# Sixth four-chunk place in the expert weight ring, with the down-projection bias, its combine weights and the final-norm buffers rehoused

A Trainium2 kernel in raw Bass, reviewed for correctness before it was run.

## The reference

~~~python
import math
import jax, jax.numpy as jnp
from jax import lax
import numpy as np
D_MODEL = 1024
BATCH = 1
SEQ = 256
DEPTH = 1
CHUNK = 64
RNN_WIDTH = 1024
RNN_BLOCKS = 16
RNN_BLOCK_DIM = RNN_WIDTH // RNN_BLOCKS
CONV_WIDTH = 4
LRU_C = 8.0
FOX_HEADS = 16
FOX_HEAD_DIM = 64
FOX_WIDTH = FOX_HEADS * FOX_HEAD_DIM
QUERY_BLOCK = 128
N_BRANCHES = 2
IN_COLS = 2 * RNN_WIDTH + 3 * FOX_WIDTH + FOX_HEADS + N_BRANCHES * D_MODEL
N_EXPERTS = 32
TOP_K = 4
D_FF = 1024
SWIGLU_LIMIT = 7.0
SWIGLU_ALPHA = 1.702
RMS_EPS = 1e-6
kernel_name = "hybrid_rglru_fox_moe_block"
def rmsnorm(x, g):
    xf = x.astype(jnp.float32)
    y = xf * lax.rsqrt(jnp.mean(xf * xf, axis=-1, keepdims=True) + RMS_EPS)
    return (y * g.astype(jnp.float32)).astype(x.dtype)
def causal_depthwise_conv(x, w, b):
    c = x.shape[-1]
    y = lax.conv_general_dilated(
        x, w[:, None, :].astype(x.dtype), window_strides=(1,),
        padding=[(CONV_WIDTH - 1, 0)],
        dimension_numbers=("NWC", "WIO", "NWC"), feature_group_count=c)
    return y + b.astype(x.dtype)
def _lin_combine(left, right):
    a_l, b_l = left
    a_r, b_r = right
    return a_l * a_r, a_r * b_l + b_r
def rg_lru(xc, w_rg, b_rg, w_ig, b_ig, lru_lambda):
    bsz, s, r = xc.shape
    xb = xc.reshape(bsz, s, RNN_BLOCKS, RNN_BLOCK_DIM)
    gate_r = jnp.einsum('bshi,hij->bshj', xb, w_rg).reshape(bsz, s, r) + b_rg
    gate_i = jnp.einsum('bshi,hij->bshj', xb, w_ig).reshape(bsz, s, r) + b_ig
    rt = jax.nn.sigmoid(gate_r.astype(jnp.float32))
    it = jax.nn.sigmoid(gate_i.astype(jnp.float32))
    log_a = -LRU_C * rt * jax.nn.softplus(-lru_lambda.astype(jnp.float32))
    a = jnp.exp(log_a)
    mult = jnp.sqrt(-jnp.expm1(2.0 * log_a))
    bterm = mult * (it * xc.astype(jnp.float32))
    nc = s // CHUNK
    a_c = a.reshape(bsz, nc, CHUNK, r).transpose(1, 0, 2, 3)
    b_c = bterm.reshape(bsz, nc, CHUNK, r).transpose(1, 0, 2, 3)
    def step(h0, ab):
        ac, bc = ab
        acum, bcum = lax.associative_scan(_lin_combine, (ac, bc), axis=1)
        h = acum * h0[:, None, :] + bcum
        return h[:, -1, :], h
    h0 = jnp.zeros((bsz, r), jnp.float32)
    _, hs = lax.scan(step, h0, (a_c, b_c))
    return hs.transpose(1, 0, 2, 3).reshape(bsz, s, r)
def forgetting_attention(q, k, v, cum_logf):
    s = q.shape[2]
    scale = 1.0 / math.sqrt(FOX_HEAD_DIM)
    outs = []
    for i in range(s // QUERY_BLOCK):
        q0 = i * QUERY_BLOCK
        q1 = q0 + QUERY_BLOCK
        logits = jnp.einsum('bhqd,bhkd->bhqk', q[:, :, q0:q1].astype(jnp.float32),
                            k[:, :, :q1].astype(jnp.float32)) * scale
        logits = logits + (cum_logf[:, :, q0:q1, None] - cum_logf[:, :, None, :q1])
        qpos = jnp.arange(q0, q1)[:, None]
        kpos = jnp.arange(q1)[None, :]
        logits = jnp.where(kpos <= qpos, logits, -jnp.inf)
        p = jax.nn.softmax(logits, axis=-1).astype(v.dtype)
        outs.append(jnp.einsum('bhqk,bhkd->bhqd', p, v[:, :, :q1]))
    return jnp.concatenate(outs, axis=2)
def moe_ffn(h, w_router, b_router, w_gate_up, b_gate_up, w_down, b_down):
    bsz, s, d = h.shape
    t = h.reshape(bsz * s, d)
    logits = (t @ w_router).astype(jnp.float32) + b_router.astype(jnp.float32)
    top_v, top_i = lax.top_k(logits, TOP_K)
    top_w = jax.nn.softmax(top_v, axis=-1)
    combine = jnp.sum(jax.nn.one_hot(top_i, N_EXPERTS, dtype=jnp.float32) * top_w[..., None], axis=1)
    combine = combine.astype(h.dtype)
    out = jnp.zeros_like(t)
    for e in range(N_EXPERTS):
        gu = t @ w_gate_up[e] + b_gate_up[e]
        gate = jnp.minimum(gu[:, :D_FF], SWIGLU_LIMIT)
        up = jnp.clip(gu[:, D_FF:], -SWIGLU_LIMIT, SWIGLU_LIMIT)
        glu = gate * jax.nn.sigmoid(SWIGLU_ALPHA * gate)
        y = ((up + 1.0) * glu) @ w_down[e] + b_down[e]
        out = out + combine[:, e:e + 1] * y
    return out.reshape(bsz, s, d)
def setup_inputs(seed: int = 0) -> dict:
    key = jax.random.key(seed)
    ks = jax.random.split(key, 24)
    f32 = jnp.float32
    nrm = lambda k, shape, scale: jax.random.normal(k, shape, f32) * scale
    u = jax.random.uniform(ks[9], (RNN_WIDTH,), f32, 0.9, 0.999)
    sig_l = u ** (1.0 / LRU_C)
    lru_lambda = jnp.log(sig_l) - jnp.log1p(-sig_l)
    return {
        "x": nrm(ks[0], (BATCH, SEQ, D_MODEL), 1.0),
        "g_mix": 1.0 + nrm(ks[1], (D_MODEL,), 0.02),
        "w_in": nrm(ks[2], (D_MODEL, IN_COLS), D_MODEL ** -0.5),
        "conv_w": nrm(ks[3], (CONV_WIDTH, RNN_WIDTH), CONV_WIDTH ** -0.5),
        "conv_b": nrm(ks[4], (RNN_WIDTH,), 0.01),
        "w_rg": nrm(ks[5], (RNN_BLOCKS, RNN_BLOCK_DIM, RNN_BLOCK_DIM), RNN_BLOCK_DIM ** -0.5),
        "b_rg": nrm(ks[6], (RNN_WIDTH,), 0.01),
        "w_ig": nrm(ks[7], (RNN_BLOCKS, RNN_BLOCK_DIM, RNN_BLOCK_DIM), RNN_BLOCK_DIM ** -0.5),
        "b_ig": nrm(ks[8], (RNN_WIDTH,), 0.01),
        "lru_lambda": lru_lambda,
        "b_f": 2.0 + nrm(ks[10], (FOX_HEADS,), 0.1),
        "w_lru_out": nrm(ks[11], (RNN_WIDTH, D_MODEL), RNN_WIDTH ** -0.5),
        "w_fox_out": nrm(ks[12], (FOX_WIDTH, D_MODEL), FOX_WIDTH ** -0.5),
        "w_o": nrm(ks[13], (D_MODEL, D_MODEL), D_MODEL ** -0.5),
        "g_ffn": 1.0 + nrm(ks[14], (D_MODEL,), 0.02),
        "w_router": nrm(ks[15], (D_MODEL, N_EXPERTS), D_MODEL ** -0.5),
        "b_router": nrm(ks[16], (N_EXPERTS,), 0.01),
        "w_gate_up": nrm(ks[17], (N_EXPERTS, D_MODEL, 2 * D_FF), D_MODEL ** -0.5),
        "b_gate_up": nrm(ks[18], (N_EXPERTS, 2 * D_FF), 0.01),
        "w_down": nrm(ks[19], (N_EXPERTS, D_FF, D_MODEL), D_FF ** -0.5),
        "b_down": nrm(ks[20], (N_EXPERTS, D_MODEL), 0.01),
        "g_final": 1.0 + nrm(ks[21], (D_MODEL,), 0.02),
    }
def reference(x, g_mix, w_in, conv_w, conv_b, w_rg, b_rg, w_ig, b_ig, lru_lambda, b_f,
              w_lru_out, w_fox_out, w_o, g_ffn, w_router, b_router, w_gate_up, b_gate_up,
              w_down, b_down, g_final):
    bsz, s, _ = x.shape
    for _layer in range(DEPTH):
        h = rmsnorm(x, g_mix)
        proj = h @ w_in
        o = 0
        lru_x = proj[..., o:o + RNN_WIDTH]; o += RNN_WIDTH
        lru_gate = proj[..., o:o + RNN_WIDTH]; o += RNN_WIDTH
        q = proj[..., o:o + FOX_WIDTH]; o += FOX_WIDTH
        k = proj[..., o:o + FOX_WIDTH]; o += FOX_WIDTH
        v = proj[..., o:o + FOX_WIDTH]; o += FOX_WIDTH
        f_logit = proj[..., o:o + FOX_HEADS]; o += FOX_HEADS
        gate_lru = proj[..., o:o + D_MODEL]; o += D_MODEL
        gate_fox = proj[..., o:o + D_MODEL]
        xc = causal_depthwise_conv(lru_x, conv_w, conv_b)
        hr = rg_lru(xc, w_rg, b_rg, w_ig, b_ig, lru_lambda)
        y_lru = (hr * jax.nn.gelu(lru_gate.astype(jnp.float32), approximate=True)).astype(x.dtype)
        to_heads = lambda z: z.reshape(bsz, s, FOX_HEADS, FOX_HEAD_DIM).transpose(0, 2, 1, 3)
        logf = jax.nn.log_sigmoid(f_logit.astype(jnp.float32) + b_f.astype(jnp.float32))
        cum_logf = jnp.cumsum(logf, axis=1).transpose(0, 2, 1)
        attn = forgetting_attention(to_heads(q), to_heads(k), to_heads(v), cum_logf)
        y_fox = attn.transpose(0, 2, 1, 3).reshape(bsz, s, FOX_WIDTH)
        merged = (jax.nn.sigmoid(gate_lru) * (y_lru @ w_lru_out)
                  + jax.nn.sigmoid(gate_fox) * (y_fox @ w_fox_out))
        x = x + merged @ w_o
        x = x + moe_ffn(rmsnorm(x, g_ffn), w_router, b_router, w_gate_up, b_gate_up, w_down, b_down)
    return rmsnorm(x, g_final)
_drawn_inputs = setup_inputs
def setup_inputs(seed=0):
    import zlib
    import numpy as np
    out = dict(_drawn_inputs(seed))
    spreads = {}
    factors = {'b_rg': 26.616, 'b_ig': 25.74, 'b_gate_up': 8.0, 'b_down': 8.0, 'g_final': 20.972}
    for name, (base, spread) in spreads.items():
        noise = np.random.default_rng([zlib.crc32(name.encode()), seed]).standard_normal(out[name].shape)
        drawn = base * np.exp(spread * noise) if base else spread * noise
        out[name] = __import__('jax').numpy.asarray(drawn.astype(out[name].dtype))
    for name, factor in factors.items():
        out[name] = (out[name] * factor).astype(out[name].dtype)
    return out
~~~

## The kernel before

This version passed the check below.

Parts that the change does not touch are left out, as marked.

~~~python
import math
from contextlib import ExitStack
import numpy as np
import concourse.bass as bass
from concourse import mybir
F32 = mybir.dt.float32
F32R = mybir.dt.float32r
I32 = mybir.dt.int32
ALU = mybir.AluOpType
ACT = mybir.ActivationFunctionType
AX = mybir.AxisListType
P = 128
S, D = 256, 1024
TT = S // P
KT = D // P
HEADS, HD = 16, 64
N_EXP, TOP_K, FF = 32, 4, 1024
CONV = 4
RMS_EPS = 1e-6
LRU_C = 8.0
LIMIT, ALPHA = 7.0, 1.702
MASKED = -1e30
BIG = 3.0e38
CC = 256
CHUNK = 2048
MIX_RING = 5
SLOTS = 64
ROUNDS = S // SLOTS
PAIRS = N_EXP // 2
GU_CHUNKS, DN_CHUNKS = KT, KT // 2
EXP_CHUNKS = GU_CHUNKS + DN_CHUNKS
ALL_CHUNKS = N_EXP * EXP_CHUNKS
C_LRU, C_K, C_Q, C_V, C_LG, C_GL, C_GF, C_WL, C_WF, C_WO = (4 * i for i in range(10))
MIX_CHUNKS = 40
W_IN_COL = {C_LRU: 0, C_K: 3072, C_Q: 2048, C_V: 4096, C_LG: 1024, C_GL: 5136, C_GF: 6160}
F_COL = 5120
assert MIX_CHUNKS % MIX_RING == 0
def together(e0):
    return [(e, c) for lo, hi in ((0, GU_CHUNKS), (GU_CHUNKS, EXP_CHUNKS)) for e in (e0, e0 + 1) for c in range(lo, hi)]
ORDER = together(0) + [(e, c) for e in range(2, N_EXP - 2) for c in range(EXP_CHUNKS)] + together(N_EXP - 2)
PLACE = {ec: q for q, ec in enumerate(ORDER)}
SCRATCH = 1024
N_PLACES = 24
PAIR_AT = [0, 2, 4, 6, 8, 10, 20, 22, 12, 14, 16, 18]
SINGLES = 12
QUAD_AT = [0, 4, 8, 20, 12]
FIRST = [p + i for p in PAIR_AT for i in range(2)]
COMB_AT = 16
QUAD_FROM, QUAD_TO = EXP_CHUNKS * 8, EXP_CHUNKS * (N_EXP - 4)
def plan():
    loads = [(h, 1, FIRST[h % N_PLACES]) for h in range(N_PLACES + SINGLES)]
    for turn, h in enumerate(range(N_PLACES + SINGLES, QUAD_FROM, 2)):
        loads.append((h, 2, PAIR_AT[(turn + SINGLES // 2) % len(PAIR_AT)]))
    for turn, h in enumerate(range(QUAD_FROM, ALL_CHUNKS, 4)):
        p = QUAD_AT[turn % len(QUAD_AT)]
        if h < QUAD_TO:
            loads.append((h, 4, p))
        elif h < ALL_CHUNKS - 2 * DN_CHUNKS:
            loads += [(h, 2, p), (h + 2, 2, p + 2)]
        else:
            loads += [(h + m, 1, p + m) for m in range(4)]
    return loads
LOADS = plan()
BY_HALVES = range(N_PLACES - 4, N_PLACES)
AFTER, COUNT, LOAD_OF, PLACE_OF, TOTAL = [], [], {}, {}, [0] * N_PLACES
_last = {}
for _i, (_h, _n, _p) in enumerate(LOADS):
    AFTER.append(max((_last.get(_p + _m, -1) for _m in range(_n))))
    TOTAL[_p] += 2 if _i in BY_HALVES else 1
    COUNT.append(TOTAL[_p])
    for _m in range(_n):
        _last[_p + _m] = _h + _m
        LOAD_OF[_h + _m], PLACE_OF[_h + _m] = _i, _p + _m
EARLY = {12: 0, 14: 1, 16: 2, 18: 3, 20: 4, 22: 5, 24: 6, 29: 7, 33: 8, 36: 9, 37: 10, 38: 11}
IDLE_PLACES = range(16, 20)
LAST_USE = max(h for h, p in PLACE_OF.items() if p in IDLE_PLACES)
BDN_LOAD = next(i for i, (h, _, _) in enumerate(LOADS) if h >= 12 * EXP_CHUNKS)
NVEC = 72
V_GMIX, V_CONVW, V_CONVB, V_BRG, V_BIG, V_LAM, V_GFFN = 0, 8, 40, 48, 56, 64, 72
def hybrid_block(nc, x, g_mix, w_in, conv_w, conv_b, w_rg, b_rg, w_ig, b_ig, lru_lambda, b_f,
                 w_lru_out, w_fox_out, w_o, g_ffn, w_router, b_router, w_gate_up, b_gate_up,
                 w_down, b_down, g_final, out):
    ctx = ExitStack()
    with ctx:
        def sb(name, shape, dt=F32):
            return ctx.enter_context(nc.sbuf_tensor(name, shape, dt))
        def bank(name):
            return ctx.enter_context(nc.psum_tensor(name, [P, 512], F32))
        def sem(name):
            return ctx.enter_context(nc.semaphore(name))
        def alias(name, shape, dt, at):
            return nc.alloc_sbuf_tensor_at(name, shape, dt, offset=at)
        BUF = 4 * CHUNK
        PADDED = 4 * KT * (S + CONV - 1)
# ... lines 95 to 97 left out
        def take(n=BUF):
            at = where[0]
            where[0] += n
            return at
        def room(name, n):
            sb(name, [P, n // 4])
            return nc.sbuf_base - n
# ... lines 105 to 119 left out
        XC = alias("XC", [P, KT, S], F32, xc_at)
        r_at, i_at = at["r"], at["i"]
        R = alias("R", [P, KT, S], F32, r_at)
        I = alias("I", [P, KT, S], F32, i_at)
        y_hi = alias("y_hi", [P, KT, S], F32R, r_at)
        y_lo = alias("y_lo", [P, KT, S], F32R, i_at)
        LG = alias("LG", [P, KT, S], F32, lg_at)
        Q = alias("Q", [P, KT, S], F32, q_at)
        K = alias("K", [P, KT, S], F32, k_at)
        V = alias("V", [P, TT, D], F32, v_at)
        gl_at = take()
        GL = alias("GL", [P, KT, S], F32, gl_at)
        GF = alias("GF", [P, KT, S], F32, lp_at)
        probs_at = at["att"]
        L = alias("L", [P, 2, 3 * P], F32, probs_at)
        PT = alias("PT", [P, 2, 3 * P], F32, probs_at + 4 * 2 * 3 * P)
        bias_at = room("bias", 4 * 512)
        bias = [alias(f"bias{i}", [P, 3 * P], F32, b) for i, b in enumerate((bias_at, probs_at + 2 * 4 * 2 * 3 * P))]
        decay_rows = nc.dram_tensor("decay_rows", [HEADS, 3 * P], F32, kind="Internal").ap()
# ... lines 139 to 152 left out
        flag_i = sb("flag_i", [1, 1], I32)
        def flat(t):
            return t[:, :, :].rearrange("p a b -> p (a b)")
        gate_w = flat(GL)[:, 0:1024].rearrange("p (j o) -> p j o", j=KT)
# ... lines 157 to 161 left out
        mult = flat(lru_pad)[:, 0:2048].rearrange("p (j s) -> p j s", j=KT)
        xs = flat(K).rearrange("p (t d) -> p t d", t=TT)
        a_sq = flat(GL)[:, 0:2048].rearrange("p (j s) -> p j s", j=KT)
        mg = XC
        tmp = GL[:, 0:2, :]
        x2 = alias("x2", [P, TT, D], F32, hh_at)
        def as_read(t):
            return t.rearrange("q t (m i n) -> q t m i n", m=2, i=4)
        assert [place_at[p] for p in FIRST] == [at[n] for n in (
            "spare", "spare2", "spare3", "spare4", "spare5", "spare6", "spare7", "lg", "k", "v", "q", "att",
            "mix0", "hl", "mix1", "lp",
            "xc", "mix2", "mix3", "whi0", "r", "i", "whi1", "mix4")]
        slot = [alias(f"slot{i}", [P, CHUNK], F32, p) for i, p in enumerate(place_at)]
        pairs = {i: alias(f"pair{i}", [P, 2 * CHUNK], F32, place_at[i]) for i in sorted({p for _, n, p in LOADS if n == 2})}
        quads = {i: alias(f"quad{i}", [P, 4 * CHUNK], F32, place_at[i]) for i in QUAD_AT}
        spill = 0
        yo = slot[IDLE_PLACES[1]].rearrange("p (t d) -> p t d", t=TT)
        h2T_tail = alias("h2T_tail", [P, 2, S], F32, gl_at + 4 * 512)
        def strips(c):
            return as_read(x2)[:, :, c // 2, :, c % 2 * 64:c % 2 * 64 + 64]
        def h2T_at(k):
            return x_sb[:, k % 2, k // 2 * S:(k // 2 + 1) * S] if k < KT - 2 else h2T_tail[:, k % 2, :]
        bgu = alias("bgu", [P, 512], F32, bias_at)
        bdn = slot[IDLE_PLACES[2]][0:N_EXP, 0:D]
        combT = slot[IDLE_PLACES[2]][0:N_EXP, D:D + S]
        gfin_b = slot[IDLE_PLACES[0]][:, 0:D]
        junk = [slot[IDLE_PLACES[0]][:, D:2 * D], yo[:, 1, :]]
        gate = flat(x_sb)[:, 0:512]
        selW = flat(x_sb)[:, 512:1024].rearrange("p (t i n) -> p t i n", t=TT, i=2)
        up = flat(x_sb)[:, 1024:1536]
        actT = gate.rearrange("p (j h s) -> p j h s", h=2, s=SLOTS)
        actT_late = flat(x_sb)[:, 512:1024].rearrange("p (j h s) -> p j h s", h=2, s=SLOTS)
        Y = flat(x_sb)[:, 1536:2048]
        actT_first = Y.rearrange("p (j h s) -> p j h s", h=2, s=SLOTS)
        Y_last = flat(GL)[:, 0:512]
        hg = flat(GL)[:, 0:1024].rearrange("p (k i s) -> p k i s", k=KT, i=2)
        selWT = flat(GL)[:, 1024:1536].rearrange("p (i n) -> p i n", i=2)
        sel = flat(GL)[:, 1536:1792].rearrange("p (t i s) -> p t i s", t=TT, i=2)
        onehot = alias("onehot", [P, 4, SLOTS], F32, wr_at)
        EW = N_EXP + TOP_K
        lg, rep, top8, msk, expw = (sb(n, [P, TT, w]) for n, w in (("lg", EW), ("rep", EW), ("top8", 8), ("msk", N_EXP), ("expw", N_EXP)))
        tri, ones = (alias(n, [P, P], F32, at)[:, :] for n, at in (("tri", gl_at + 4 * 1024), ("ones", gl_at + 4 * (1024 + P))))
        comb = flat(GL)[:, 1920:1920 + TT * N_EXP].rearrange("p (t e) -> p t e", t=TT)
        pos = flat(GL)[:, 1792:1792 + TT * N_EXP].rearrange("p (t e) -> p t e", t=TT)
        sq = [flat(GL)[:, 0:CC], flat(GL)[:, CC:2 * CC]]
        g2 = alias("g2", [2, 4 * P], F32, lg_at)
        gain = vec[:, V_GFFN:V_GFFN + KT].rearrange("p (i m) -> p m i", i=4)
        nothing = stat[:, 68:69]
        pj = [bank("pj0"), bank("pj1")]
        acc_pair = [ctx.enter_context(nc.psum_tensor(n, [P, 1024], F32)) for n in ("s", "pt")]
        ps, (pt, po) = ([both[:, 0:512], both[:, 512:1024]] for both in acc_pair)
        ga, gb = bank("ga"), bank("gb")
        ob = [po, ga]
        gate_banks = [ps, [ga, gb]]
        v_banks = [[pj[0], po], [pj[1], gb]]
        xT_bank = [ps[0], ps[1], pt, po]
# ... lines 218 to 283 left out
        def _(sp):
            for t in range(TT):
                sp.dma_start(x_sb[:, t, :], x[0, t * P:(t + 1) * P, :]).then_inc(x_loaded[t], 16)
            def load_src(e, c, n):
                if c < GU_CHUNKS:
# ... lines 289 to 292 left out
                return rows.rearrange("e (p i) n -> p (e i n)", i=4)[:, i0 * CHUNK:(i0 + n) * CHUNK]
            free_after = {mix_at[i]: (lambda c=MIX_CHUNKS - MIX_RING + i: sp.wait_ge(chunk_done, c + 1)) for i in range(MIX_RING)}
            for name in ("spare", "spare2", "spare3", "spare4", "spare5", "spare6", "spare7"):
                free_after[at[name]] = lambda: None
# ... lines 297 to 303 left out
            free_after[xc_at] = lambda: (sp.wait_ge(m_hi_ready, 5), sp.wait_ge(m_lo_ready, 5))
            free_after[whi_at[0]] = lambda: sp.wait_ge(chunk_done, MIX_CHUNKS - 1)
            def load_expert(load):
                h, n, p = LOADS[load]
# ... lines 308 to 310 left out
                else:
                    sp.wait_ge(chunk_done, MIX_CHUNKS + AFTER[load] + 1)
                to = {1: slot, 2: pairs, 4: quads}[n][p]
                if n < 4 or c < GU_CHUNKS:
# ... lines 315 to 358 left out
            for q in range(4):
                sp.dma_start(bgu[q * N_EXP:(q + 1) * N_EXP, :], b_gate_up[:, q * 512:(q + 1) * 512]).then_inc(late_loaded, 16)
            for load in range(len(EARLY) + 1, BY_HALVES[0]):
                load_expert(load)
            for part in range(2):
                if part == 0:
                    sp.wait_ge(half_chunk, 3)
                else:
                    sp.wait_ge(chunk_done, MIX_CHUNKS)
                for load in BY_HALVES:
                    h, _, p = LOADS[load]
                    cols = slice(part * CHUNK // 2, (part + 1) * CHUNK // 2)
                    sp.dma_start(slot[p][:, cols], load_src(*ORDER[h], 1)[:, cols]).then_inc(loaded[p], 16)
            for load in range(BY_HALVES[-1] + 1, len(LOADS) - 1):
                if load == BDN_LOAD:
                    sp.wait_ge(chunk_done, MIX_CHUNKS + LAST_USE + 1)
                    sp.dma_start(bdn, b_down[:, :]).then_inc(late_loaded, 16)
                load_expert(load)
            h, _, p = LOADS[-1]
            sp.wait_ge(chunk_done, MIX_CHUNKS + AFTER[-1] + 1)
            for part, landed in enumerate((loaded[p], end_loaded)):
                cols = slice(part * CHUNK // 2, (part + 1) * CHUNK // 2)
                sp.dma_start(slot[p][:, cols], load_src(*ORDER[h], 1)[:, cols]).then_inc(landed, 16)
            sp.dma_start(gfin_b, g_final.rearrange("(a n) -> a n", a=1).broadcast_to([P, D])).then_inc(norm_loaded, 16)
            sp.wait_ge(flag_ready, 1)
            over = sp.value_load(flag_i[0:1, 0:1], min_val=0, max_val=1)
            with sp.If(over > 0):
                sp.wait_ge(chunk_done, MIX_CHUNKS + ALL_CHUNKS)
                with sp.Fori(1, ROUNDS) as r:
                    with sp.Fori(0, N_EXP) as e:
                        for c in range(EXP_CHUNKS):
                            sp.wait_ge(chunk_done, r * ALL_CHUNKS + e * EXP_CHUNKS + (MIX_CHUNKS + c - EXP_CHUNKS + 1))
                            sp.dma_start(slot[spill + c][:, :], load_src(e, c, 1)).then_inc(loaded[spill + c], 16)
            sp.end_ifs()
            for n, (t, h) in enumerate(((0, 0), (0, 1), (1, 0))):
                sp.wait_ge(final_ready, n + 1)
                sp.dma_start(out[0, t * P:(t + 1) * P, h * 512:(h + 1) * 512],
                             yo[:, t, h * 512:(h + 1) * 512]).then_inc(out_stored, 16)
            sp.wait_ge(out_stored, 16 * TT * 2)
        @block.gpsimd
        def _(g):
# ... lines 400 to 425 left out
            g.iota(iota[:, :, :], pattern=[[0, 2], [1, SLOTS]], base=1, channel_multiplier=0,
                   allow_small_or_imprecise_dtypes=True).then_inc(pick_ready, 1)
            g.wait_ge(first_hi_rear, 1)
            g.tensor_tensor(w_lo[0][:, KT // 2:, :], mix[0][:, CHUNK // 2:].rearrange("p (k n) -> p k n", k=KT // 2),
# ... lines 430 to 443 left out
        def _(act):
# ... lines 445 to 465 left out
            act.wait_ge(tile1_scale, 2)
            act.activation(xs[:, 1, 512:], x_sb[:, 1, 512:], ACT.Identity, scale=stat[:, 5:6]).then_inc(xs_rear, 1)
            def evac(c):
                g, j = c // 4 * 4, c % 4
                act.wait_ge(chunk_done, c + 1)
                src = pj[c % 2][:, :].rearrange("p (a s) -> p a s", a=2)
                if g == C_V:
                    if j % 2:
                        for t in range(TT):
                            act.activation(V[:, t, (j - 1) * CC:(j + 1) * CC], v_banks[j // 2][t][:, :], ACT.Identity).then_inc(act_evac, 1)
                    return
                elif g == C_LRU:
# ... lines 478 to 636 left out
            for t in range(TT):
                act.wait_ge(neg_top, t + 1)
                act.activation(expw[:, t, :], lg[:, t, TOP_K:], ACT.Exp, bias=stat[:, 30 + t:31 + t]).then_inc(exp_top, 1)
            act.wait_ge(vec_ready, 2)
            def hg_copy(p):
# ... lines 642 to 646 left out
            def sigmoid_of(n, to=sig):
                act.wait_ge(gate_ready, n + 1)
                act.activation(to[:, :], gate, ACT.Sigmoid, scale=ALPHA).then_inc(sig_ready, 1)
            def actT_copy(n, to=actT, src=pj[0]):
                act.wait_ge(act_transposed, n + 1)
                act.activation(to, src[:, :].rearrange("p (j h s) -> p j h s", h=2, s=SLOTS), ACT.Identity).then_inc(actT_ready, 1)
            def selWT_copy(p, src=pj[1]):
                act.wait_ge(selw_transposed, p + 1)
                act.activation(selWT, src[:, :].rearrange("p (i n) -> p i n", i=2), ACT.Identity).then_inc(selwt_ready, 1)
            def Y_copy(n, chunks=None):
                act.wait_ge(chunk_done, n * EXP_CHUNKS + (MIX_CHUNKS + EXP_CHUNKS) if chunks is None else chunks)
                act.activation(Y, gb[:, :], ACT.Identity).then_inc(y_ready, 1)
            def first_copy(j, ready):
# ... lines 660 to 674 left out
            Y_copy(0, MIX_CHUNKS + 2 * GU_CHUNKS + DN_CHUNKS)
            actT_copy(1)
            Y_copy(1)
            for n in range(2, N_EXP - 1):
                sigmoid_of(n)
                if n % 2 and n + 1 < N_EXP:
                    hg_copy(n // 2 + 1)
                if n == N_EXP - 2:
                    actT_copy(n, actT_late, gb)
                else:
                    actT_copy(n)
                if n % 2 == 0:
                    if n:
                        act.wait_ge(scattered, TT * n)
                    selWT_copy(n // 2, ga if n == N_EXP - 2 else pj[1])
                if n < N_EXP - 2:
                    Y_copy(n)
                if n == COMB_AT:
                    act.wait_ge(combT_psum, 1)
                    act.activation(combT, pj[0][0:N_EXP, 0:S], ACT.Identity).then_inc(combT_ready, 1)
            sigmoid_of(N_EXP - 1)
            actT_copy(N_EXP - 1)
            act.wait_ge(chunk_done, MIX_CHUNKS + ALL_CHUNKS - DN_CHUNKS)
            act.activation(Y, gb[:, :], ACT.Identity).then_inc(y_ready, 1)
            act.wait_ge(flag_ready, 1)
            over = act.value_load(flag_i[0:1, 0:1], min_val=0, max_val=1)
            with act.If(over > 0):
                with act.Fori(1, ROUNDS) as r:
                    with act.Fori(0, PAIRS) as p:
                        pair, n = r * PAIRS + p, r * N_EXP + p * 2
                        hg_copy(pair)
                        sigmoid_of(n)
                        act.wait_ge(scattered, n * TT)
                        selWT_copy(pair)
                        actT_copy(n)
# ... lines 710 to 716 left out
            act.wait_ge(bank_done, 1)
            act.activation(junk[0][:, 0:512], acc[0][0][:, :], ACT.Square, accum_out=stat[:, 62:63]).then_inc(sumsq3, 1)
            act.wait_ge(scattered, TT * N_EXP - 1)
            act.activation(junk[0][:, 512:], acc[0][1][:, :], ACT.Square, accum_out=stat[:, 63:64]).then_inc(sumsq3, 1)
            act.wait_ge(sumsq3, 2)
            act.wait_ge(norm_part, 1)
            act.activation(stat[:, 64:65], stat[:, 63:64], ACT.Sqrt, scale=1.0 / D, bias=stat[:, 72:73]).then_inc(rms3, 1)
            act.wait_ge(bank_done, 2)
            act.activation(junk[0][:, 0:512], acc[1][0][:, :], ACT.Square, accum_out=stat[:, 74:75]).then_inc(sumsq3, 1)
            act.wait_ge(norm_part, 2)
            act.activation(junk[0][:, 512:], acc[1][1][:, :], ACT.Square, accum_out=stat[:, 75:76]).then_inc(sumsq3, 1)
            act.wait_ge(sumsq3, 4)
            act.wait_ge(norm_part, 3)
            act.activation(stat[:, 65:66], stat[:, 75:76], ACT.Sqrt, scale=1.0 / D, bias=stat[:, 73:74]).then_inc(rms3, 1)
            act.wait_ge(norm_part, 4)
            link(act.activation(yo[:, 1, 512:], yo[:, 1, 512:], ACT.Identity, scale=stat[:, 45:46]))
            act.dma_start(out[0, P:, 512:], yo[:, 1, 512:]).then_inc(out_stored, 16)
        @block.vector
        def _(dve):
# ... lines 736 to 751 left out
            for half in range(2):
                cols = slice(half * 512, (half + 1) * 512)
                v.tensor_scalar(xs[:, 0, cols], x_sb[:, 0, cols], stat[:, 4:5], None, ALU.mult).then_inc(xs_ready, 1)
            dve.wait_ge(rms_ready, 2)
            v.reciprocal(stat[:, 5:6], stat[:, 3:4]).then_inc(tile1_scale, 1)
            dve.wait_ge(tile1_scale, 2)
            v.tensor_scalar(xs[:, 1, 0:512], x_sb[:, 1, 0:512], stat[:, 5:6], None, ALU.mult).then_inc(xs_ready, 1)
            dve.wait_ge(first_front, 16)
            v.tensor_copy(w_hi[0][:, 0:KT // 2, :], mix[0].rearrange("p (k n) -> p k n", k=KT)[:, 0:KT // 2, :]).then_inc(first_hi, 1)
# ... lines 761 to 952 left out
            for c in range(3):
                dve.wait_ge(chunk_done, C_WO + c + 1)
                v.tensor_tensor(strips(c).rearrange("q t i n -> q t n i"),
                                x_sb[:, :, c * CC:(c + 1) * CC].rearrange("q t (n i) -> q t n i", i=4),
                                pj[c % 2][:, :].rearrange("q (t n i) -> q t n i", t=TT, i=4), ALU.add).then_inc(dve_evac, 1)
                if C_WO + c + 2 < MIX_CHUNKS:
                    split_lower(C_WO + c + 2)
            def add_last(t):
                v.tensor_tensor(strips(3)[:, t, :, :].rearrange("q i n -> q n i"),
                                x_sb[:, t, 3 * CC:].rearrange("q (n i) -> q n i", i=4),
                                pj[1 - t][:, t * CC:(t + 1) * CC].rearrange("q (n i) -> q n i", i=4), ALU.add).then_inc(x2_last, 1)
            def copy_h2T(t):
                dve.wait_ge(h2T_psum, 4 + 2 * t)
                cols = slice(t * P, (t + 1) * P)
                v.tensor_copy(h2T_tail[:, :, cols], acc[1][1][:, :].rearrange("p (a b) -> p a b", a=2)[:, :, cols]).then_inc(h2T_last, 1)
            def sum_squares(t):
                dve.wait_ge(sumsq2, TT * 3 + t + 1)
# ... lines 970 to 978 left out
            def mask(t):
                link(v.match_replace(rep[:, t, :], top8[:, t, :], lg[:, t, :], -BIG))
                v.tensor_tensor(msk[:, t, :], rep[:, t, TOP_K:], lg[:, t, TOP_K:], ALU.not_equal).then_inc(mask_ready, 1)
            def negate_top(t):
                v.tensor_scalar(stat[:, 30 + t:31 + t], top8[:, t, TOP_K:TOP_K + 1], -1.0, None, ALU.mult).then_inc(neg_top, 1)
            def positions(t):
                dve.wait_ge(mask_ready, t + 1)
# ... lines 986 to 992 left out
            logits(0)
            dve.wait_ge(chunk_done, MIX_CHUNKS)
            add_last(1)
            mask(0)
            copy_h2T(1)
            sum_squares(1)
            def combine_weights():
# ... lines 1000 to 1002 left out
                link(v.reciprocal(stat[:, 34:36], stat[:, 32:34]))
                v.tensor_tensor(comb, expw[:, :, :], stat[:, 34:36].unsqueeze(2).broadcast_to([P, TT, N_EXP]), ALU.mult).then_inc(comb_ready, 1)
                dve.wait_ge(comb_ready, 1)
            def find_overflow():
# ... lines 1007 to 1143 left out
        def _(pe):
            mm = nc.tensor.matmul
            pe.wait_ge(ident_ready, 1)
            def stay_awake(count, to=pj[1]):
                for _ in range(count):
                    mm(to[:, 0:P], ident[:, :], ident[:, :], start=True, stop=True)
            stay_awake(8)
            pe.wait_ge(norm_loaded, 16)
            nc.tensor.transpose(gb[:, 0:KT], rows[V_GMIX:V_GMIX + KT, :], ident[0:KT, 0:KT]).then_inc(vec_psum, 1)
            stay_awake(8)
            for t in range(TT):
# ... lines 1155 to 1163 left out
            def transpose_vectors():
                pe.wait_ge(rows_loaded, 96)
                for i in range(4):
                    nc.tensor.transpose(ga[:, NVEC + 2 * i:NVEC + 2 * i + 2], g2[:, :].rearrange("m (n i) -> m i n", i=4)[:, i, :], ident[0:2, 0:2])
                nc.tensor.transpose(ga[:, 0:NVEC], rows[0:NVEC, :], ident[0:NVEC, 0:NVEC]).then_inc(vec_psum, 1)
            def free_pj(c):
                if c - 2 >= C_WL:
# ... lines 1171 to 1220 left out
            def first_chunk():
                front, rear = range(0, KT // 2), range(KT // 2, KT)
                def product(w, x_, k, first=False, end=False):
                    for a in range(2):
                        last = mm((pj[0], gb)[a][:, 0:S], w[0][:, k, a * P:(a + 1) * P], x_[:, k, :], start=first, stop=end)
# ... lines 1226 to 1266 left out
            def sum_f_parts():
                pe.wait_ge(f_parts_ready, 1)
                pe.wait_ge(pick_ready, 1)
                mm(po[0:2 * HEADS, 0:S], pick[:, 0:2 * HEADS], f_parts, start=True, stop=True).then_inc(f_psum, 1)
            for c in range(KT):
                chunk(C_K + c)
# ... lines 1273 to 1336 left out
            def x2_transpose(c, tiles=range(TT)):
# ... lines 1338 to 1344 left out
                last.then_inc(h2T_psum, 1)
            def route(c, t):
                for k in (2 * c, 2 * c + 1):
                    last = mm((ga, gb)[t][:, 0:N_EXP], h2T_at(k)[:, t * P:(t + 1) * P], wr[:, k, :], start=(k == 0),
                              stop=(k == KT - 1))
                return last
            def last_chunk():
                b, r = (MIX_CHUNKS - 1) % 2, (MIX_CHUNKS - 1) % MIX_RING
                pe.wait_ge(lo_front_ready, MIX_CHUNKS)
                free_pj(MIX_CHUNKS - 1)
                for t in range(TT):
                    for k in range(KT):
                        if t == 0 and k == KT // 2:
                            pe.wait_ge(lo_back_ready, MIX_CHUNKS - 1)
                        if t == 0 and k == KT - 2:
                            pe.wait_ge(h2T_ready, 2)
# ... lines 1361 to 1365 left out
                        if t == 1 and k == KT - 1:
                            pe.wait_ge(h2T_ready, 3)
                            route(2, 0)
                            pe.wait_ge(h2T_last, 1)
                            route(3, 0).then_inc(router_psum, 1)
                        for n, (w, x_) in enumerate(((w_hi[b], y_hi), (w_hi[b], y_lo), (w_lo[r], y_hi))):
                            last = mm(pj[b - t][:, t * CC:(t + 1) * CC], x_[:, k, t * P:(t + 1) * P], w[:, k, :],
# ... lines 1373 to 1391 left out
            pe.wait_ge(mask_ready, 1)
            mm(pos_at[0], tri, msk[:, 0, :], start=True, stop=True).then_inc(pos_psum, 1)
            mm(pos_at[1], ones, msk[:, 0, :], start=True, stop=False)
            pe.wait_ge(h2T_ready, 4)
            route(2, 1)
            pe.wait_ge(h2T_last, 2)
            route(3, 1).then_inc(router_psum, 1)
            def transpose_max():
                pe.wait_ge(maxp_ready, 1)
                nc.tensor.transpose(po[0:1, 0:P], stat[:, 36:37], ident[:, :]).then_inc(maxT_psum, 1)
            def add_residual(t, h):
                mm(acc[t][h][:, :], ident[:, :], as_read(x2)[:, t, h, :, :].rearrange("q i n -> q n i"), start=False, stop=True,
                   skip_group_check=True)
            def gather_half(b):
# ... lines 1406 to 1409 left out
                last.then_inc(gathered, 1)
            def gate_up_bias(i, start=True):
                for b in range(2):
                    half = slice(b * 2 * N_EXP, (b + 1) * 2 * N_EXP)
                    mm(pj[b][:, :], onehot[half, 2 * i:2 * i + 2, :].rearrange("p h s -> p (h s)"), bgu[half, :], start=start,
                       stop=False, skip_group_check=not start)
            def gate_up(i, chunk_at, pair=None, between=None):
                if pair != 0:
                    gate_up_bias(i)
                for c in range(GU_CHUNKS):
# ... lines 1420 to 1429 left out
                    if pair == 0 and c == 2:
                        pe.wait_ge(late_loaded, 64)
                        pe.wait_ge(onehot_ready, 1)
                        gate_up_bias(0, start=False)
# ... lines 1434 to 1437 left out
                        last = mm(pj[q // 2][h:h + SLOTS, :], hg[:, c, i, :], w[:, q * 512:(q + 1) * 512],
                                  start=(pair == 0 and c == 0), stop=(c == GU_CHUNKS - 1), skip_group_check=(pair == 0))
                    last.then_inc(chunk_done, 1)
            def transpose_selW(to=pj[1]):
                for i in range(2):
                    for t in range(TT):
                        last = nc.tensor.transpose(to[:, (i * TT + t) * P:(i * TT + t + 1) * P], selW[:, t, i, :], ident[:, :])
                last.then_inc(selw_transposed, 1)
            def transpose_act(to=pj[0]):
                for j in range(4):
                    last = nc.tensor.transpose(to[:, j * P:(j + 1) * P],
                                               up.rearrange("p (r i) -> p i r", i=4)[:, j, :], ident[:, :])
                last.then_inc(act_transposed, 1)
            def transpose_comb():
                for t in range(TT):
                    last = nc.tensor.transpose(pj[0][0:N_EXP, t * P:(t + 1) * P], comb[:, t, :], ident[:, :])
                last.then_inc(combT_psum, 1)
            def add_down_bias(t):
                for h in range(2):
                    mm(acc[t][h][:, :], combT[:, t * P:(t + 1) * P], bdn[:, h * 512:(h + 1) * 512], start=False, stop=True,
                       skip_group_check=True)
            def down(i, chunk_at, actT=actT, to=gb, which=range(DN_CHUNKS), second_half=None):
                for c in which:
                    w = chunk_at(GU_CHUNKS + c)
                    for a in range(2):
                        f = 2 * c + a
                        if second_half and f == KT - 1:
                            second_half()
                        for q in range(2):
                            h = SLOTS * q
                            last = mm(to[h:h + SLOTS, :], actT[:, f % 4, f // 4, :],
                                      w[:, a * D + q * 512:a * D + (q + 1) * 512], start=(f == 0), stop=(f == KT - 1))
                    last.then_inc(chunk_done, 1)
            def scatter(i, t, first=False, Y=Y, signal=None):
                for q in range(2):
                    h = SLOTS * q
# ... lines 1474 to 1487 left out
            pe.wait_ge(mask_ready, 2)
            mm(pos_at[1], tri, msk[:, 1, :], start=False, stop=True).then_inc(pos_psum, 1)
            gather_tile(1, 0)
            gather_tile(3, 0)
# ... lines 1492 to 1494 left out
            def chunk_of(n, c):
                h = PLACE[n, c]
                load = LOAD_OF[h]
                if h == LOADS[load][0]:
                    pe.wait_ge(loaded[PLACE_OF[h]], 16 * COUNT[load])
                first, n_halves, p = LOADS[load]
                return {1: slot, 2: pairs, 4: quads}[n_halves][p][:, bass.ts(h - first, CHUNK)]
            def early_transposes(c):
# ... lines 1503 to 1505 left out
                if c == 4:
                    pe.wait_ge(flag_ready, 1)
                    pe.wait_ge(selw_ready, 1)
                    transpose_selW(po)
            gate_up(0, lambda c: chunk_of(0, c), 0)
# ... lines 1511 to 1521 left out
            gather_half(1)
            pe.wait_ge(selwt_ready, 1)
            for t in range(TT):
                scatter(0, t, True)
            pe.wait_ge(actT_ready, 2)
            pe.wait_ge(hgb_ready, 1)
            down(1, lambda c: chunk_of(1, c))
            for n in range(2, N_EXP - 1):
                p, i = divmod(n, 2)
                def chunk_at(c):
                    return chunk_of(n, c)
                if i == 0:
                    pe.wait_ge(hga_ready, p)
                    pe.wait_ge(onehot_ready, p + 1)
                else:
                    pe.wait_ge(selwt_ready, p + 1)
                if n == COMB_AT + 1:
                    pe.wait_ge(combT_ready, 1)
                gate_up(i, chunk_at, p if i == 0 else None)
                if p + 1 < PAIRS:
                    if i == 0:
                        pe.wait_ge(sel_ready, p + 2)
                    else:
                        pe.wait_ge(y_ready, n)
                    gather_half(i)
                if i == 0:
                    pe.wait_ge(selw_ready, p + 1)
                    pe.wait_ge(up_ready, n + 1)
                    transpose_selW(ga if n == N_EXP - 2 else pj[1])
                pe.wait_ge(y_ready, n)
                scatter(1 - i, 0)
                pe.wait_ge(act_ready, n + 1)
                transpose_act(gb if n == N_EXP - 2 else pj[0])
                scatter(1 - i, 1)
                if n == N_EXP - 2:
                    break
                pe.wait_ge(actT_ready, n + 1)
                if i == 1 and p + 1 < PAIRS:
                    pe.wait_ge(hgb_ready, p + 1)
                down(i, chunk_at)
                if n == COMB_AT:
                    transpose_comb()
                if COMB_AT < n <= COMB_AT + TT:
                    if n == COMB_AT + 1:
                        pe.wait_ge(late_loaded, 80)
                    add_down_bias(n - COMB_AT - 1)
                if 20 <= n < 20 + 2 * TT:
                    add_residual((n - 20) // 2, n % 2)
            gate_up(1, lambda c: chunk_of(N_EXP - 1, c))
            pe.wait_ge(actT_ready, N_EXP - 1)
            pe.wait_ge(selwt_ready, PAIRS)
            down(0, lambda c: chunk_of(N_EXP - 2, c), actT_late, which=range(0, 2))
            pe.wait_ge(act_ready, N_EXP)
            transpose_act()
            down(0, lambda c: chunk_of(N_EXP - 2, c), actT_late, which=range(2, 4))
            pe.wait_ge(actT_ready, N_EXP)
            down(1, lambda c: chunk_of(N_EXP - 1, c), to=ga, which=range(0, 1))
            pe.wait_ge(y_ready, N_EXP - 1)
            scatter(0, 0)
            down(1, lambda c: chunk_of(N_EXP - 1, c), to=ga, which=range(1, DN_CHUNKS), second_half=lambda: pe.wait_ge(end_loaded, 16))
            scatter(0, 1)
# ... lines 1583 to 1586 left out
            with pe.If(over > 0):
                with pe.Fori(1, ROUNDS) as r:
                    with pe.Fori(0, PAIRS) as p:
# ... lines 1590 to 1596 left out
                        for i in range(2):
                            n = r * N_EXP + p * 2 + i
                            def chunk_at(c):
                                pe.wait_ge(loaded[spill + c], n * 16 + 16 * (TOTAL[spill + c] - N_EXP + 1))
                                return slot[spill + c][:, :]
                            gate_up(i, chunk_at)
                            pe.wait_ge(act_ready, n + 1)
                            if i == 0:
                                pe.wait_ge(selw_ready, pair + 1)
                                transpose_selW()
                            transpose_act()
                            pe.wait_ge(actT_ready, n + 1)
                            pe.wait_ge(selwt_ready, pair + 1)
                            down(i, chunk_at)
                            pe.wait_ge(y_ready, n + 1)
# ... lines 1612 to 1614 left out
_INS = ["x", "g_mix", "w_in", "conv_w", "conv_b", "w_rg", "b_rg", "w_ig", "b_ig", "lru_lambda", "b_f", "w_lru_out",
        "w_fox_out", "w_o", "g_ffn", "w_router", "b_router", "w_gate_up", "b_gate_up", "w_down", "b_down", "g_final"]
def kernel(**inputs):
# ... lines 1618 to 1621 left out
    for name in _INS:
        a = np.ascontiguousarray(inputs[name])
        arrays[f"in_{name}"] = a
        args.append(nc.dram_tensor(f"in_{name}", a.shape, mybir.dt.from_np(a.dtype), kind="ExternalInput").ap())
    out = nc.dram_tensor("out_0", inputs["x"].shape, F32, kind="ExternalOutput").ap()
# ... lines 1627 to 1630 left out
~~~

## The change

The change gives the expert weight stream a sixth four-chunk place, 16 to 19, which used to be held back for small late buffers. The down-projection bias is folded onto 128 partitions as four groups of 32 experts and stored over the finished routing scratch. The transposed combine weights are replicated into the same four groups and held briefly in the space of `selW`, so the bias is added by eight 32-row matmuls at expert 16. The final gain, scratch and output tile move to places 0 and 4, whose weight use ends earlier, and the overflow path moves to slots 8 to 19.

~~~diff
--- before.py
+++ after.py
@@ -42,9 +42,9 @@
 SCRATCH = 1024
 N_PLACES = 24
 PAIR_AT = [0, 2, 4, 6, 8, 10, 20, 22, 12, 14, 16, 18]
 SINGLES = 12
-QUAD_AT = [0, 4, 8, 20, 12]
+QUAD_AT = [0, 4, 8, 20, 12, 16]
 FIRST = [p + i for p in PAIR_AT for i in range(2)]
 COMB_AT = 16
 QUAD_FROM, QUAD_TO = EXP_CHUNKS * 8, EXP_CHUNKS * (N_EXP - 4)
 def plan():
@@ -71,10 +71,9 @@
     for _m in range(_n):
         _last[_p + _m] = _h + _m
         LOAD_OF[_h + _m], PLACE_OF[_h + _m] = _i, _p + _m
 EARLY = {12: 0, 14: 1, 16: 2, 18: 3, 20: 4, 22: 5, 24: 6, 29: 7, 33: 8, 36: 9, 37: 10, 38: 11}
-IDLE_PLACES = range(16, 20)
-LAST_USE = max(h for h, p in PLACE_OF.items() if p in IDLE_PLACES)
+GFIN_PLACE, YO_PLACE = 0, 4
 BDN_LOAD = next(i for i, (h, _, _) in enumerate(LOADS) if h >= 12 * EXP_CHUNKS)
 NVEC = 72
 V_GMIX, V_CONVW, V_CONVB, V_BRG, V_BIG, V_LAM, V_GFFN = 0, 8, 40, 48, 56, 64, 72
 def hybrid_block(nc, x, g_mix, w_in, conv_w, conv_b, w_rg, b_rg, w_ig, b_ig, lru_lambda, b_f,
@@ -173,20 +172,19 @@
             "xc", "mix2", "mix3", "whi0", "r", "i", "whi1", "mix4")]
         slot = [alias(f"slot{i}", [P, CHUNK], F32, p) for i, p in enumerate(place_at)]
         pairs = {i: alias(f"pair{i}", [P, 2 * CHUNK], F32, place_at[i]) for i in sorted({p for _, n, p in LOADS if n == 2})}
         quads = {i: alias(f"quad{i}", [P, 4 * CHUNK], F32, place_at[i]) for i in QUAD_AT}
-        spill = 0
-        yo = slot[IDLE_PLACES[1]].rearrange("p (t d) -> p t d", t=TT)
+        spill = 8
+        yo = slot[YO_PLACE].rearrange("p (t d) -> p t d", t=TT)
         h2T_tail = alias("h2T_tail", [P, 2, S], F32, gl_at + 4 * 512)
         def strips(c):
             return as_read(x2)[:, :, c // 2, :, c % 2 * 64:c % 2 * 64 + 64]
         def h2T_at(k):
             return x_sb[:, k % 2, k // 2 * S:(k // 2 + 1) * S] if k < KT - 2 else h2T_tail[:, k % 2, :]
         bgu = alias("bgu", [P, 512], F32, bias_at)
-        bdn = slot[IDLE_PLACES[2]][0:N_EXP, 0:D]
-        combT = slot[IDLE_PLACES[2]][0:N_EXP, D:D + S]
-        gfin_b = slot[IDLE_PLACES[0]][:, 0:D]
-        junk = [slot[IDLE_PLACES[0]][:, D:2 * D], yo[:, 1, :]]
+        combT = flat(x_sb)[:, 512:512 + S]
+        gfin_b = slot[GFIN_PLACE][:, 0:D]
+        junk = [slot[GFIN_PLACE][:, D:2 * D], yo[:, 1, :]]
         gate = flat(x_sb)[:, 0:512]
         selW = flat(x_sb)[:, 512:1024].rearrange("p (t i n) -> p t i n", t=TT, i=2)
         up = flat(x_sb)[:, 1024:1536]
         actT = gate.rearrange("p (j h s) -> p j h s", h=2, s=SLOTS)
@@ -198,9 +196,13 @@
         selWT = flat(GL)[:, 1024:1536].rearrange("p (i n) -> p i n", i=2)
         sel = flat(GL)[:, 1536:1792].rearrange("p (t i s) -> p t i s", t=TT, i=2)
         onehot = alias("onehot", [P, 4, SLOTS], F32, wr_at)
         EW = N_EXP + TOP_K
-        lg, rep, top8, msk, expw = (sb(n, [P, TT, w]) for n, w in (("lg", EW), ("rep", EW), ("top8", 8), ("msk", N_EXP), ("expw", N_EXP)))
+        widths = (("lg", EW), ("rep", EW), ("top8", 8), ("msk", N_EXP), ("expw", N_EXP))
+        route_at = room("route", sum(4 * TT * w for _, w in widths))
+        lg, rep, top8, msk, expw = (alias(n, [P, TT, w], F32, route_at + 4 * TT * sum(x for _, x in widths[:i]))
+                                    for i, (n, w) in enumerate(widths))
+        bdn = alias("bdn", [P, CC], F32, route_at)
         tri, ones = (alias(n, [P, P], F32, at)[:, :] for n, at in (("tri", gl_at + 4 * 1024), ("ones", gl_at + 4 * (1024 + P))))
         comb = flat(GL)[:, 1920:1920 + TT * N_EXP].rearrange("p (t e) -> p t e", t=TT)
         pos = flat(GL)[:, 1792:1792 + TT * N_EXP].rearrange("p (t e) -> p t e", t=TT)
         sq = [flat(GL)[:, 0:CC], flat(GL)[:, CC:2 * CC]]
@@ -370,16 +372,18 @@
                     cols = slice(part * CHUNK // 2, (part + 1) * CHUNK // 2)
                     sp.dma_start(slot[p][:, cols], load_src(*ORDER[h], 1)[:, cols]).then_inc(loaded[p], 16)
             for load in range(BY_HALVES[-1] + 1, len(LOADS) - 1):
                 if load == BDN_LOAD:
-                    sp.wait_ge(chunk_done, MIX_CHUNKS + LAST_USE + 1)
-                    sp.dma_start(bdn, b_down[:, :]).then_inc(late_loaded, 16)
+                    sp.wait_ge(selw_ready, 1)
+                    for g in range(4):
+                        sp.dma_start(bdn[g * N_EXP:(g + 1) * N_EXP, :], b_down[:, g * CC:(g + 1) * CC]).then_inc(late_loaded, 16)
                 load_expert(load)
             h, _, p = LOADS[-1]
             sp.wait_ge(chunk_done, MIX_CHUNKS + AFTER[-1] + 1)
             for part, landed in enumerate((loaded[p], end_loaded)):
                 cols = slice(part * CHUNK // 2, (part + 1) * CHUNK // 2)
                 sp.dma_start(slot[p][:, cols], load_src(*ORDER[h], 1)[:, cols]).then_inc(landed, 16)
+            sp.wait_ge(chunk_done, MIX_CHUNKS + max(_last[GFIN_PLACE], _last[GFIN_PLACE + 3]) + 1)
             sp.dma_start(gfin_b, g_final.rearrange("(a n) -> a n", a=1).broadcast_to([P, D])).then_inc(norm_loaded, 16)
             sp.wait_ge(flag_ready, 1)
             over = sp.value_load(flag_i[0:1, 0:1], min_val=0, max_val=1)
             with sp.If(over > 0):
@@ -686,13 +690,13 @@
                 if n % 2 == 0:
                     if n:
                         act.wait_ge(scattered, TT * n)
                     selWT_copy(n // 2, ga if n == N_EXP - 2 else pj[1])
+                if n == COMB_AT:
+                    act.wait_ge(combT_psum, 1)
+                    act.activation(combT, pj[1][:, 0:S], ACT.Identity).then_inc(combT_ready, 1)
                 if n < N_EXP - 2:
                     Y_copy(n)
-                if n == COMB_AT:
-                    act.wait_ge(combT_psum, 1)
-                    act.activation(combT, pj[0][0:N_EXP, 0:S], ACT.Identity).then_inc(combT_ready, 1)
             sigmoid_of(N_EXP - 1)
             actT_copy(N_EXP - 1)
             act.wait_ge(chunk_done, MIX_CHUNKS + ALL_CHUNKS - DN_CHUNKS)
             act.activation(Y, gb[:, :], ACT.Identity).then_inc(y_ready, 1)
@@ -1449,14 +1453,16 @@
                                                up.rearrange("p (r i) -> p i r", i=4)[:, j, :], ident[:, :])
                 last.then_inc(act_transposed, 1)
             def transpose_comb():
                 for t in range(TT):
-                    last = nc.tensor.transpose(pj[0][0:N_EXP, t * P:(t + 1) * P], comb[:, t, :], ident[:, :])
+                    for g in range(4):
+                        last = mm(pj[1][g * N_EXP:(g + 1) * N_EXP, t * P:(t + 1) * P], comb[:, t, :], ident[:, :], start=True, stop=True)
                 last.then_inc(combT_psum, 1)
-            def add_down_bias(t):
-                for h in range(2):
-                    mm(acc[t][h][:, :], combT[:, t * P:(t + 1) * P], bdn[:, h * 512:(h + 1) * 512], start=False, stop=True,
-                       skip_group_check=True)
+            def add_down_bias():
+                for t, g in ((0, 0), (0, 2), (1, 1), (1, 3), (0, 1), (0, 3), (1, 0), (1, 2)):
+                    rows_g = slice(g * N_EXP, (g + 1) * N_EXP)
+                    mm(acc[t][g // 2][:, g % 2 * CC:(g % 2 + 1) * CC], combT[rows_g, t * P:(t + 1) * P], bdn[rows_g, :],
+                       start=False, stop=True, skip_group_check=True)
             def down(i, chunk_at, actT=actT, to=gb, which=range(DN_CHUNKS), second_half=None):
                 for c in which:
                     w = chunk_at(GU_CHUNKS + c)
                     for a in range(2):
@@ -1534,10 +1540,8 @@
                     pe.wait_ge(hga_ready, p)
                     pe.wait_ge(onehot_ready, p + 1)
                 else:
                     pe.wait_ge(selwt_ready, p + 1)
-                if n == COMB_AT + 1:
-                    pe.wait_ge(combT_ready, 1)
                 gate_up(i, chunk_at, p if i == 0 else None)
                 if p + 1 < PAIRS:
                     if i == 0:
                         pe.wait_ge(sel_ready, p + 2)
@@ -1557,15 +1561,16 @@
                     break
                 pe.wait_ge(actT_ready, n + 1)
                 if i == 1 and p + 1 < PAIRS:
                     pe.wait_ge(hgb_ready, p + 1)
+                if n == COMB_AT:
+                    pe.wait_ge(selwt_ready, p + 1)
+                    transpose_comb()
                 down(i, chunk_at)
                 if n == COMB_AT:
-                    transpose_comb()
-                if COMB_AT < n <= COMB_AT + TT:
-                    if n == COMB_AT + 1:
-                        pe.wait_ge(late_loaded, 80)
-                    add_down_bias(n - COMB_AT - 1)
+                    pe.wait_ge(late_loaded, 128)
+                    pe.wait_ge(combT_ready, 1)
+                    add_down_bias()
                 if 20 <= n < 20 + 2 * TT:
                     add_residual((n - 20) // 2, n % 2)
             gate_up(1, lambda c: chunk_of(N_EXP - 1, c))
             pe.wait_ge(actT_ready, N_EXP - 1)
~~~

## The check

The check is the build for the chip, then a run in the instruction-level simulator with its race detector on. The run must end, and the outputs must be finite and agree with the reference within bounds. The ways it can end:

A. it passes
B. a data race: two accesses to the same memory (SBUF, PSUM or DRAM) that nothing orders, a PSUM bank conflict among them
C. a semaphore race: a wait that different increments can meet, or an increment or clear that is not ordered with a wait and can change what the wait sees
D. deadlock or hang: instructions wait on each other for ever, whether the build finds the cycle, the simulator stops, or the run times out
E. NaN or inf turns up in an output or on the way
F. wrong values: finite, but they differ from the reference by more than the check allows
G. a read of memory that was never written or still holds another tile's data, or an access out of bounds
H. the build refuses the kernel: no space, an operand or instruction that the hardware rules do not allow, or a check of the builder such as low-precision accumulation
I. the chip stops the program with an error

## The review, before the run

**Load ring.** With six entries in `QUAD_AT`, quads run from h=96 to 335 in turns 0 to 59, so turn 60 returns to place 0. The first quad at 16 is h=116. Its `AFTER` covers pairs 92 to 95, the previous users of 16 to 19. The last users are:
- place 0: h=360 (places 0 to 3: 360 to 363)
- place 4: h=364
- place 19: h=383

`COUNT` and `TOTAL` are derived from the plan, so `chunk_of` and the `end_loaded` split follow. A quad at 16 needs places 17 and 18 adjacent in memory. The allocation is not shown, but every buffer in 12 to 19 appears to be `BUF` long, and the padded one is place 23.

**Final buffers.** The gain DMA into slot 0 waits for `max(_last[GFIN_PLACE], _last[GFIN_PLACE + 3]) + 1`, which is chunk_done 404, after chunk 363. The visible scratch writes to `junk[0]` follow `bank_done`, after all expert reads; `yo` should too. Overflow uses slots 8 to 19, disjoint from 0 and 4. Its wait starts at 16*(TOTAL+1) for r=1, which is right for any place. Safe.

**`bdn` over routing scratch.** The scratch is 4*2*144 = 1152 bytes and `bdn` covers 1024, so it overwrites `lg`, `rep`, `top8`, `msk` and half of `expw`. Alias offsets 0, 288, 576, 640 and 896 are multiples of 32. SP waits `selw_ready >= 1`. `selW` needs `comb` and the positions, which depend on the exponentials and on the PE reads of `msk`. `positions` waits for the mask, so the mask should be folded into `pos` and not read later. Safe on that reading.

**`late_loaded`.** Four bgu DMAs give 64 and four bdn DMAs bring it to 128; PE waits for 128. The 64 wait cannot be met by a bdn increment. The load before `BDN_LOAD` (h=140) waited for chunk 119, by which time PE had passed that wait. The bdn DMAs precede the weights of expert 16 on SP, so there is no deadlock.

**`pj[1]` at n=16.** `up_ready` frees it for `transpose_selW`, and `selwt_ready >= 9` frees it for `transpose_comb`. ACT reads after `combT_psum`, and PE waits `combT_ready` before expert 17's bias overwrites it. ACT performs `selWT_copy(8)`, then `combT`, then `Y_copy(16)`, which matches PE's order. `scattered` reaches 32 before PE blocks. No cycle.

**Indices.** `combT[g*32+e, token]` meets `bdn[g*32+e, c]`, giving column g*256+c. That is half `g // 2`, offset `(g % 2) * 256`. All four quadrants and 256 columns of `combT` are written before the read. `acc` was opened by the first scatter, so `start=False` accumulates.

**Bank conflicts on PE.** The eight matmuls use four distinct banks and four distinct row groups in each set of four. A second write to a bank follows an earlier matmul in its own row group, which ends after the first write to that bank. Column tiles of `transpose_comb` share a bank in different quadrants, which the Trainium skill's PSUM page allows.

**Legality.** Row starts at 96 are new here. The Trainium skill's TensorE page lists 0/32/64/96 as tile positions. The builder's own derivation of the position is not visible, so some doubt remains.

**Least trust: `combT` in the space of `selW`.** ACT's write is after PE's transposes of pair 8. The next writer is the builder of `selW` for pair 9, whose code is not shown. If it waits only on `selw_transposed`, it can run during expert 16's down projection and race with `combT`. If it comes after the vector engine has waited for expert 17's gate/up chunks, PE order puts it after `add_down_bias()`. `sel` for pair 10 cannot be written before expert 17's gather, and pair preparation naturally sits there. Confining the whole bias step to n=16 fits that schedule.

Chances: A 66%, B 14%, C 1%, D 2%, E 1%, F 3%, G 2%, H 10%, I 1%.

Forecast: A.

## The result

The version failed with a data race.

~~~text
PsumBankConflict: PSUM bank conflict (core 0): PE WRITE(s) and the earlier PE WRITE(s) both use PSUM bank 2, partitions 0-31, and nothing orders them: the earlier instruction is PE instruction #3215 and engine PE is only synchronized with PE instructions through #3198. PSUM collision: two Tensor Engine matmuls from different row tiles (stationary operands at SBUF partitions 0 and 32, tiling mode 32x128) write the same PSUM bank quadrant (partitions 0-127 and 0-127) without ordering. The PE array runs different row tiles of one tiling mode concurrently; on trn2 this is NRT error 1004 (PSUM_COLLISION) at 4 or more fp32 columns per matmul and silently wrong sums at 1-2 columns. Order the two with a semaphore wait, or put them on different banks. (neuron-cc's scheduler fences such pairs, in a pass concourse does not run; Tile serializes the accesses to each PSUM bank.)
Prior Instruction I-6784 :  PE Matmult wait:S[combT_ready]>=1 out=[dt.float32@s_set:[[1024, 128], [1, 256]]] in=[dt.float32@bdn_133_set:[[256, 32], [1, 256]], dt.float32@x_sb_61_set+512:[[2048, 32], [1, 128]]] start_tensor_calc=False stop_tensor_calc=True tile_size=(32, 128) tile_position=(0, 0) 
Current Instruction I-6788 :  PE Matmult out=[dt.float32@s_set+256:[[1024, 128], [1, 256]]] in=[dt.float32@bdn_133_set+8192:[[256, 32], [1, 256]], dt.float32@x_sb_61_set+66048:[[2048, 32], [1, 128]]] start_tensor_calc=False stop_tensor_calc=True tile_size=(32, 128) tile_position=(32, 0) 
~~~

## The repair

A later version passed the same check. Against the failing version:

~~~diff
--- before.py
+++ after.py
@@ -1452,22 +1452,24 @@
                     last = nc.tensor.transpose(to[:, j * P:(j + 1) * P],
                                                up.rearrange("p (r i) -> p i r", i=4)[:, j, :], ident[:, :])
                 last.then_inc(act_transposed, 1)
             def transpose_comb():
                 for t in range(TT):
                     for g in range(4):
                         last = mm(pj[1][g * N_EXP:(g + 1) * N_EXP, t * P:(t + 1) * P], comb[:, t, :], ident[:, :], start=True, stop=True)
                 last.then_inc(combT_psum, 1)
             def add_down_bias():
-                for t, g in ((0, 0), (0, 2), (1, 1), (1, 3), (0, 1), (0, 3), (1, 0), (1, 2)):
-                    rows_g = slice(g * N_EXP, (g + 1) * N_EXP)
-                    mm(acc[t][g // 2][:, g % 2 * CC:(g % 2 + 1) * CC], combT[rows_g, t * P:(t + 1) * P], bdn[rows_g, :],
-                       start=False, stop=True, skip_group_check=True)
+                for step in range(2):
+                    for t, g in ((0, step), (0, step + 2), (1, 1 - step), (1, 3 - step)):
+                        rows_g = slice(g * N_EXP, (g + 1) * N_EXP)
+                        mm(acc[t][g // 2][:, g % 2 * CC:(g % 2 + 1) * CC], combT[rows_g, t * P:(t + 1) * P], bdn[rows_g, :],
+                           start=False, stop=True, skip_group_check=True).then_inc(combT_psum, 1)
+                    pe.wait_ge(combT_psum, 5 + 4 * step)
             def down(i, chunk_at, actT=actT, to=gb, which=range(DN_CHUNKS), second_half=None):
                 for c in which:
                     w = chunk_at(GU_CHUNKS + c)
                     for a in range(2):
                         f = 2 * c + a
                         if second_half and f == KT - 1:
                             second_half()
                         for q in range(2):
                             h = SLOTS * q
~~~

## Why

**The fault.** The new `add_down_bias` splits the 32-row bias product into four column groups held in different partition quarters:

`rows_g = slice(g * N_EXP, (g + 1) * N_EXP)`

`combT[rows_g, ...]` and `bdn[rows_g, :]` therefore start at partitions 0, 32, 64 or 96. Each matmul is a 32-row tile at one of four rows of the PE array. The output is `acc[t][g // 2][:, g % 2 * CC:(g % 2 + 1) * CC]`, so two groups share one PSUM bank and write its two 256-column halves.

The order is `((0, 0), (0, 2), (1, 1), (1, 3), (0, 1), (0, 3), (1, 0), (1, 2))`. The first four matmuls touch four different banks and the last four touch the same banks again, each from another row tile:

| bank | first write | second write |
|---|---|---|
| `acc[0][0]` | 1st, row 0 | 5th, row 32 |
| `acc[0][1]` | 2nd, row 64 | 6th, row 96 |
| `acc[1][0]` | 3rd, row 32 | 7th, row 0 |
| `acc[1][1]` | 4th, row 96 | 8th, row 64 |

No semaphore wait stands between the two halves of the list.

**The message.** The prior instruction writes `s_set` from `tile_position=(0, 0)` and carries `wait:S[combT_ready]>=1`, so it is pair (0, 0). The current one writes `s_set+256` with `bdn_133_set+8192`. Since 8192 = 32 × 256, it reads from partition 32, so g = 1. Its `x_sb` offset 66048 = 32 × 2048 + 512 gives t = 0. It is pair (0, 1), the fifth matmul, and the instruction names agree (I-6784 and I-6788).

The last fact PE has about its own work comes through `combT_ready`. ACT raises that after waiting for `combT_psum`, which the last matmul of `transpose_comb` signals. Between that matmul and the bias come the 4 × 2 × 2 = 16 matmuls of `down`. #3198 plus 16 is #3214, and the next is #3215. This fits the message if the numbering skips the waits, which the tool does not state.

The old function read its operands only from partitions 0 to 31 and wrote each bank once, with one row tile, so this hazard did not exist.

**The repair.** The loop over `step` issues the same eight products in the same order. Each matmul now carries `.then_inc(combT_psum, 1)`, and after the first four comes `pe.wait_ge(combT_psum, 5 + 4 * step)`, which is 5. `transpose_comb` gave 1 and the four matmuls give 4, so the wait passes only when all four first writes have completed. A semaphore increment attached to a matmul fires on completion, so this is real ordering and not merely a silenced check.

Reusing `combT_psum` is harmless to ACT. Its wait for 1 precedes `combT_ready`, and PE issues the extra increments only after `combT_ready`.

The second wait, for 9, orders the last four matmuls before whatever PE does next. Whether anything later needs it is not shown. Signals on the first four and the single wait for 5 would remove the four conflicts in the table (not run).

**What has nothing to do with it.** The sixth quad place, the moved final buffers, the `bdn` space over the routing scratch, `combT` in the space of `selW`, and `transpose_comb` are unchanged between the failing and the passing version.

**Not settled.** The tool stopped at the first pair. The other three follow from the code. The message also does not say whether these two matmuls would overlap in time on hardware.

## On a chip

It can do harm: the Trainium skill's PSUM page reports that TensorE writes from different row tiles of one tiling mode into one bank and quadrant raise error 1004 at 4 or more fp32 columns, and these matmuls write 256 columns each. Nothing shown settles whether this order would actually overlap on silicon, because three other matmuls are issued between the two writes to each bank; for the fifth and sixth matmuls, one of those three is in the second write's own row tile. The page leaves the synchronisation to software, and the failing code had none.

## The review in hindsight

The review reached the right place and closed it wrongly. It wrote: "A second write to a bank follows an earlier matmul in its own row group, which ends after the first write to that bank." The first half is true: the fifth matmul follows the third in row tile 32. The second half fails for the seventh and eighth even by issue order: the earlier matmuls in their row tiles are the first and second, issued before the third and fourth, which are the first writes to those banks.

For the fifth, and likewise the sixth, the step assumes that sharing a row tile makes the fifth matmul wait for the third to end. Nothing in the code does that. The Trainium skill's TensorE page says the fill of one matmul overlaps the drain of the one before, so issue order and completion order do not exclude overlap. The PSUM page says different row tiles may not access one bank at the same time and that software must synchronise them.

Writing out bank and start partition for the eight tuples shows four banks written twice from two row tiles. Looking next for a `wait_ge` on a PE-completed signal between the fourth and fifth matmul finds none.

The race that the review trusted least was another one, `combT` in the space of `selW`, in code left out above. A version with that placement unchanged later passed. The doubt about starts at partition 96 was also answered: the repaired version keeps them and builds.

## What to carry to other kernels

When a matmul is split over partition quarters, list for each product the start partition of its stationary operand and the PSUM bank of its output. Two products of one tiling mode with different row tiles and one PSUM bank quadrant need a wait on a completion semaphore or an explicit drain between them, even on the same engine and in disjoint columns; different banks also serve. Program order on PE and an interleaved issue order do not count as that ordering. Column tiles that share a row tile are the other case: they may write different quadrants of one bank together.
